# A change to a kernel

A Trainium2 kernel in raw Bass for eight cores. Each change is traced through the code before it is run; then its result is given, and at the end why.

## The reference

~~~python
import jax, jax.numpy as jnp
from jax import lax
import numpy as np
D_MODEL = 1024
BATCH = 8
SEQ = 2048
DEPTH = 1
DEC_BATCH = 128
DEC_SEQ = 8
PAST_LEN = 16384
PAGE_SIZE = 128
D_A = D_MODEL
D_B = D_MODEL
K_A = 3
K_B = 31
PLE_DIM = 256
EPS = 1e-6
LN_EPS = 1e-5
SPLITS = [D_A, 2 * D_A, 3 * D_A, 4 * D_A,
          4 * D_A + D_B, 4 * D_A + 2 * D_B, 4 * D_A + 3 * D_B,
          4 * D_A + 3 * D_B + D_MODEL]
D_IN = 4 * D_A + 3 * D_B + 2 * D_MODEL
kernel_name = "hybrid_shortconv_conformer_conv_decoder_step"
def _rmsnorm(x, g):
    xf = x.astype(jnp.float32)
    y = xf * lax.rsqrt(jnp.mean(xf * xf, axis=-1, keepdims=True) + EPS)
    return (y * g.astype(jnp.float32)).astype(x.dtype)
def _layernorm(x, g, b):
    xf = x.astype(jnp.float32)
    mu = jnp.mean(xf, axis=-1, keepdims=True)
    xc = xf - mu
    var = jnp.mean(xc * xc, axis=-1, keepdims=True)
    y = xc * lax.rsqrt(var + LN_EPS) * g.astype(jnp.float32) + b.astype(jnp.float32)
    return y.astype(x.dtype)
def _causal_dwconv(x_ext, w):
    c = x_ext.shape[-1]
    return lax.conv_general_dilated(
        x_ext, w[:, None, :].astype(x_ext.dtype), window_strides=(1,), padding='VALID',
        dimension_numbers=('NWC', 'WIO', 'NWC'), feature_group_count=c)
def _layer(h, p, buf_a, buf_b, g_mix, w_in, w_conv_a, w_out_a, w_conv_b, b_conv_b,
           ln_g, ln_b, w_out_b, w_o, w_pe, g_ple, w_pg):
    u = _rmsnorm(h, g_mix)
    proj = jnp.einsum('ntd,de->nte', u, w_in)
    a_b, a_c, a_h, a_z, b_v, b_g, b_z, gate_a, gate_b = jnp.split(proj, SPLITS, axis=-1)
    s = a_c * a_h
    ext_a = jnp.concatenate([buf_a.astype(s.dtype), s], axis=1)
    ya = a_b * _causal_dwconv(ext_a, w_conv_a) * jax.nn.silu(a_z)
    ya = jnp.einsum('ntc,cd->ntd', ya, w_out_a)
    new_buf_a = ext_a[:, -(K_A - 1):]
    v = b_v * jax.nn.sigmoid(b_g)
    ext_b = jnp.concatenate([buf_b.astype(v.dtype), v], axis=1)
    c = _causal_dwconv(ext_b, w_conv_b) + b_conv_b
    yb = jax.nn.silu(_layernorm(c, ln_g, ln_b)) * jax.nn.silu(b_z)
    yb = jnp.einsum('ntc,cd->ntd', yb, w_out_b)
    new_buf_b = ext_b[:, -(K_B - 1):]
    m = jax.nn.sigmoid(gate_a) * ya + jax.nn.sigmoid(gate_b) * yb
    h = h + jnp.einsum('ntd,de->nte', m, w_o)
    pe = jnp.einsum('ntp,pd->ntd', p.astype(h.dtype), w_pe)
    pg = jax.nn.sigmoid(jnp.einsum('ntd,de->nte', _rmsnorm(h, g_ple), w_pg))
    h = h + pg * pe
    return h, new_buf_a, new_buf_b
def setup_inputs(seed: int = 0) -> dict:
    key = jax.random.key(seed)
    ks = jax.random.split(key, 24)
    f32 = jnp.float32
    def nrm(k, shape, scale):
        return jax.random.normal(k, shape, f32) * scale
    return {
        "x_prompt": nrm(ks[0], (BATCH, SEQ, D_MODEL), 1.0),
        "x_sample": nrm(ks[1], (DEC_BATCH, DEC_SEQ, D_MODEL), 1.0),
        "state_conv_a": nrm(ks[2], (DEPTH, DEC_BATCH, K_A - 1, D_A), 1.0),
        "state_conv_b": nrm(ks[3], (DEPTH, DEC_BATCH, K_B - 1, D_B), 0.5),
        "p_prompt": nrm(ks[4], (DEPTH, BATCH, SEQ, PLE_DIM), 1.0),
        "p_sample": nrm(ks[5], (DEPTH, DEC_BATCH, DEC_SEQ, PLE_DIM), 1.0),
        "g_mix": 1.0 + nrm(ks[6], (DEPTH, D_MODEL), 0.02),
        "w_in": nrm(ks[7], (DEPTH, D_MODEL, D_IN), D_MODEL ** -0.5),
        "w_conv_a": nrm(ks[8], (DEPTH, K_A, D_A), K_A ** -0.5),
        "w_out_a": nrm(ks[9], (DEPTH, D_A, D_MODEL), D_A ** -0.5),
        "w_conv_b": nrm(ks[10], (DEPTH, K_B, D_B), K_B ** -0.5),
        "b_conv_b": nrm(ks[11], (DEPTH, D_B), 0.02),
        "ln_g": 1.0 + nrm(ks[12], (DEPTH, D_B), 0.02),
        "ln_b": nrm(ks[13], (DEPTH, D_B), 0.02),
        "w_out_b": nrm(ks[14], (DEPTH, D_B, D_MODEL), D_B ** -0.5),
        "w_o": nrm(ks[15], (DEPTH, D_MODEL, D_MODEL), D_MODEL ** -0.5),
        "w_pe": nrm(ks[16], (DEPTH, PLE_DIM, D_MODEL), PLE_DIM ** -0.5),
        "g_ple": 1.0 + nrm(ks[17], (DEPTH, D_MODEL), 0.02),
        "w_pg": nrm(ks[18], (DEPTH, D_MODEL, D_MODEL), D_MODEL ** -0.5),
        "g_final": 1.0 + nrm(ks[19], (D_MODEL,), 0.02),
    }
def reference(x_prompt, x_sample, state_conv_a, state_conv_b, p_prompt, p_sample,
              g_mix, w_in, w_conv_a, w_out_a, w_conv_b, b_conv_b, ln_g, ln_b,
              w_out_b, w_o, w_pe, g_ple, w_pg, g_final):
    n_p = x_prompt.shape[0]
    hp, hs = x_prompt, x_sample
    na_p, nb_p, na_s, nb_s = [], [], [], []
    for i in range(DEPTH):
        lw = (g_mix[i], w_in[i], w_conv_a[i], w_out_a[i], w_conv_b[i], b_conv_b[i],
              ln_g[i], ln_b[i], w_out_b[i], w_o[i], w_pe[i], g_ple[i], w_pg[i])
        za = jnp.zeros((n_p, K_A - 1, D_A), hp.dtype)
        zb = jnp.zeros((n_p, K_B - 1, D_B), hp.dtype)
        hp, ba, bb = _layer(hp, p_prompt[i], za, zb, *lw)
        na_p.append(ba)
        nb_p.append(bb)
        hs, sa, sb = _layer(hs, p_sample[i], state_conv_a[i], state_conv_b[i], *lw)
        na_s.append(sa)
        nb_s.append(sb)
    y_prompt = _rmsnorm(hp, g_final)
    y_sample = _rmsnorm(hs, g_final)
    return (y_prompt, y_sample, jnp.stack(na_p), jnp.stack(nb_p), jnp.stack(na_s), jnp.stack(nb_s))
~~~

## The kernel

This version passes the check below. Parts that the changes do not touch are left out, as marked.

~~~python
import contextlib
import itertools
import numpy as np
import concourse.bass as bass
import concourse.mybir as mybir
from concourse.bass_utils import run_bass_kernel_spmd
F32 = mybir.dt.float32
BF16 = mybir.dt.bfloat16
AF = mybir.ActivationFunctionType
ALU = mybir.AluOpType
D = 1024
NCH = 8
KB = 31
EPS = 1e-6
LN_EPS = 1e-5
NTOK = 2176
V_GMIX, V_GPLE, V_BCONV, V_LNG, V_LNB = 0, 8, 16, 24, 32
V_WCA = 40
NV = 64
NPH = 8
NBL = 256
NQ = 8
NLAG = 5
NWIN = 336
CHUNKS = [(0, 512), (512, 512), (1024, 512), (1536, 512), (2048, 128)]
class Sched:
    def __init__(self, nc):
        self.nc = nc
        self.ops = []
        self.last_writer = {}
        self.readers = {}
        self.chan_count = {}
        self.inherit = {}
    def alias(self, new, old):
        got = set()
        for r in old:
            w = self.last_writer.get(r)
            if w is not None:
                got.add(w)
            got.update(self.readers.get(r, {}).values())
            got |= self.inherit.get(r, set())
        for r in new:
            self.inherit[r] = self.inherit.get(r, set()) | got
    def add(self, eng, fn, reads=(), writes=(), dma=None):
        idx = len(self.ops)
        chan = eng if dma is None else ("dma", dma)
        deps = set()
        raw = set()
        for r in reads:
            w = self.last_writer.get(r)
            if w is not None:
                deps.add(w)
                raw.add(w)
        for r in writes:
            deps |= self.inherit.pop(r, set())
            w = self.last_writer.get(r)
            if w is not None:
                deps.add(w)
            for rd in self.readers.get(r, {}).values():
                deps.add(rd)
        keep = set()
        for d in deps:
            o = self.ops[d]
            if o["chan"] == eng and dma is None:
                if eng == "pe":
                    continue
            keep.add(d)
        for r in reads:
            self.readers.setdefault(r, {})[chan] = idx
        for r in writes:
            self.last_writer[r] = idx
            self.readers[r] = {}
        seq = None
        if dma is not None:
            seq = self.chan_count.get(chan, 0) + 1
            self.chan_count[chan] = seq
        self.ops.append(dict(eng=eng, chan=chan, fn=fn, deps=keep, dma=dma, seq=seq,
                             signal=dma is not None))
        for d in keep:
            self.ops[d]["signal"] = True
        return idx
    def emit(self, final_wait_eng="sp"):
# ... lines 83 to 85 left out
        for o in ops:
            if o["dma"] is None and o["signal"]:
                cnt[o["chan"]] = cnt.get(o["chan"], 0) + 1
                o["seq"] = cnt[o["chan"]]
# ... lines 90 to 93 left out
        with contextlib.ExitStack() as st:
            sems = {}
            for c in chans:
                nm = "s_" + (c if isinstance(c, str) else "d_" + str(c[1]))
                sems[c] = st.enter_context(nc.semaphore(nm))
            block = st.enter_context(nc.Block())
            final = {}
            for o in ops:
                if o["dma"] is not None:
                    final[o["chan"]] = o["seq"] * 16
            def run(engname, e):
                waited = {}
                for o in ops:
# ... lines 107 to 109 left out
                    for d in o["deps"]:
                        od = ops[d]
                        v = od["seq"] * (16 if od["dma"] is not None else 1)
                        if v > need.get(od["chan"], 0):
                            need[od["chan"]] = v
# ... lines 115 to 120 left out
                    if o["signal"]:
                        ins.then_inc(sems[o["chan"]], 16 if o["dma"] is not None else 1)
                if engname == final_wait_eng:
                    for c, v in final.items():
# ... lines 125 to 127 left out
            def _(e):
                run("pe", e)
            @block.scalar
            def _(e):
                run("act", e)
            @block.vector
            def _(e):
                run("dve", e)
            @block.gpsimd
            def _(e):
                run("pool", e)
            @block.sync
            def _(e):
                run("sp", e)
def build_program():
    nc = bass.Bass("TRN2", target_bir_lowering=False)
    def din(name, shape):
        return nc.dram_tensor(name, shape, F32, kind="ExternalInput").ap()
    def dout(name, shape):
        return nc.dram_tensor(name, shape, F32, kind="ExternalOutput").ap()
# ... lines 148 to 161 left out
    gfin_d = din("gfin", [128, D])
    gple_d = din("gple", [128, D])
    ident_d = din("ident", [128, 128])
    y_d = dout("y", [NTOK, D])
    ncap_d = dout("nca_p", [128, NCH * 2])
    ncbp_d = dout("ncb_p", [128, NCH * 32])
    ncas_d = dout("nca_s", [128, NCH * 32])
    ncbs_new_d = dout("ncb_s_new", [128, NCH * 128])
    ncbs_hist_d = dout("ncb_s_hist", [352, D])
    vd = [nc.dram_tensor(f"vd{j}", [128, 2048], BF16, kind="Internal").ap() for j in range(NCH)]
    vsd = [nc.dram_tensor(f"vsd{j}", [128, 128], BF16, kind="Internal").ap() for j in range(NCH)]
    csd = [nc.dram_tensor(f"csd{j}", [128, 128], F32, kind="Internal").ap() for j in range(NCH)]
    with contextlib.ExitStack() as st:
        BASE = 16512
        SIZE = 229344 - BASE
        st.enter_context(nc.sbuf_tensor("arena", [128, SIZE - 64], mybir.dt.uint8))
        size_of = {F32: 4, BF16: 2}
        def at(name, shape, dt, off):
            n = size_of[dt]
            for s in shape[1:]:
                n *= s
            assert off % 32 == 0 and off + n <= SIZE - 64, (name, off, n)
            return nc.alloc_sbuf_tensor_at("t_" + name, shape, dt, offset=BASE + off)
        cur = [0]
        def take(n):
            o = cur[0]
            cur[0] += (n + 31) // 32 * 32
            return o
        def sb(name, shape, dt):
            n = size_of[dt]
            for s in shape[1:]:
                n *= s
            return at(name, shape, dt, take(n))
        o_uT = [take(8 * n * 2) for _, n in CHUNKS]
        uT = [at(f"uT{i}", [128, NCH, n], BF16, o_uT[i]) for i, (_, n) in enumerate(CHUNKS)]
        o_cb = take(NCH * NTOK * 4)
        cb = at("cb", [128, NCH, NTOK], F32, o_cb)
        cbb = cb.bitcast(BF16)
        vecs = sb("vecs", [128, NV], F32)
        idb = sb("idb", [128, 128], BF16)
        onesf = sb("onesf", [128, 128], F32)
        mask = sb("mask", [128, 128], BF16)
        mhalf = sb("mhalf", [128, 1], F32)
        epsc = sb("epsc", [128, 1], F32)
        o_hista = cur[0]
        hista = sb("hista", [128, NCH, 32], F32)
        ssq = sb("ssq", [128, 64], F32)
        msq = sb("msq", [128, 64], F32)
        rsd = sb("rsd", [128, 64], F32)
        vkeep = sb("vkeep", [128, NCH, 32], F32)
        vkeep_s = sb("vkeep_s", [128, NCH, 128], F32)
        skeep = sb("skeep", [128, NCH, 2], F32)
        skeep_s = sb("skeep_s", [128, NCH, 32], F32)
        o_acc = take(2 * NTOK * 4)
        accs = at("accs", [128, NTOK], F32, o_acc)
        accq = at("accq", [128, NTOK], F32, o_acc + NTOK * 4)
        wo_t = at("wo_t", [128, NCH, D], BF16, o_acc)
        NRING = 8
        o_ring = cur[0]
        GSLOT = 0
        ring = [sb(f"ring{i}", [128, NCH, 128], BF16) for i in range(NRING)]
        NTMP = 8
        tmp = [sb(f"tmp{i}", [128, 512], F32) for i in range(NTMP)]
        o_X = cur[0]
        tw = sb("tw", [128, NCH * NQ * NLAG, NPH], BF16)
        NVST = 4
        vrow = sb("vrow", [128, NVST * 512], BF16)
        vst = [vrow[:, 512 * i:512 * i + 512] for i in range(NVST)]
        v8 = [sb(f"v8{i}", [128, NQ, 340], BF16) for i in range(2)]
        NWP = 3
        Wp = [sb(f"Wp{i}", [128, 4 * NLAG, 128], BF16) for i in range(NWP)]
        NC8 = 4
        c8 = [sb(f"c8{i}", [128, 2, NBL], F32) for i in range(NC8)]
        c8s = [sb(f"c8s{i}", [128, NQ, 16], F32) for i in range(2)]
        vs8 = [sb(f"vs8{i}", [128, NQ, 16], BF16) for i in range(2)]
        EARLY = ["tw"] + [f"vst{i}" for i in range(NVST)] + [f"v80{c}" for c in "zph"] + [f"v80p{q}" for q in range(NQ)]
        MID = EARLY + [f"v81{c}" for c in "zph"] + [f"v81p{q}" for q in range(NQ)] + [f"Wp{i}" for i in range(NWP)]
        LATE = MID + [f"c8{i}" for i in range(NC8)] + [f"c8s{i}" for i in range(2)] + [f"vs8{i}" for i in range(2)]
        o_s2end = cur[0]
        cur[0] = o_X
        sx = sb("sx", [128, 10, NBL], F32)
        sxf = sx.rearrange("p a m -> p (a m)")
        sexts = sb("sexts", [128, 160], F32)
        bzh = sb("bzh", [128, 512], F32)
        SX_RES = [f"sx{si}" for si in range(4)] + ["sxh", "sextsh", "sextsn", "bzh"]
        assert cur[0] <= o_X + 5120 + 4096 + 5440
        o_ya = cur[0]
        yaT = sb("yaT", [128, NCH, NTOK], BF16)
        YA_RES = [f"ya{j}_{si}" for j in range(NCH) for si in range(5)]
        cur[0] = max(cur[0], o_s2end)
        o_r4 = o_cb + 4 * NTOK * 4
        NXS = 6
        xs1 = [at(f"x1{i}", [128, D], F32, o_r4 + 4096 * i) for i in range(NXS)]
        NXB = 4
        xb1 = [at(f"xb1{i}", [128, D], BF16, o_r4 + 4096 * NXS + 2048 * i) for i in range(NXB)]
        X1_RES = [f"x1{i}" for i in range(NXS)] + [f"xb1{i}" for i in range(NXB)]
        wpg_t = at("wpg_t", [128, NCH, D], BF16, o_uT[0])
        A = [at(f"A{i}", [128, D], F32, o) for i, o in enumerate((o_uT[2], o_uT[2] + 4096, o_ya))]
        xb = [at(f"xb{i}", [128, D], BF16, o_uT[3] + 2048 * i) for i in range(2)]
        u2T = [at(f"u2T{i}", [128, NCH, 128], BF16, o_uT[3] + 4096 + 2048 * i) for i in range(2)]
        xs = [at(f"xs{i}", [128, D], F32, o) for i, o in enumerate((o_X, o_X + 4096, o_ya + 4096))]
        wpe_t = at("wpe_t", [128, 2, D], BF16, o_X + 8192)
        gple = at("gple", [128, D], F32, o_ring + 2048 * GSLOT)
        B = [at(f"B{i}", [128, D], F32, o_ya + 4096 * (2 + i)) for i in range(2)]
        yt = [at(f"yt{i}", [128, D], F32, o_ya + 4096 * (4 + i)) for i in range(2)]
        gfin = at("gfin", [128, D], F32, o_ya + 4096 * 6)
        pT = [at(f"pT{i}", [128, 2, 128], BF16, o_hista + 512 * i) for i in range(2)]
        ps = st.enter_context(nc.psum_tensor("ps", [128, 8, 512], F32))
        psb = ps.bitcast(BF16)
        S = Sched(nc)
        free_banks = list(range(8))
        def balloc():
            return free_banks.pop(0)
        def bfree(*bs):
            free_banks.extend(bs)
        def two(b0, b1, c0, c1, step=1):
            lo, hi = min(b0, b1), max(b0, b1)
            return ps[:, lo:hi + 1:hi - lo, c0:c1:step]
        def balloc2():
            age, lo = min((max(free_banks.index(b), free_banks.index(b + 1)), b) for b in free_banks if b + 1 in free_banks)
            free_banks.remove(lo)
            free_banks.remove(lo + 1)
            return lo, lo + 1
        tmp_ctr = [0]
        def talloc():
            k = tmp_ctr[0] % NTMP
            tmp_ctr[0] += 1
            return k
        SWQ = 6
        swq_ctr = [0]
        def swq():
            r = f"swq{swq_ctr[0] % SWQ}"
            swq_ctr[0] += 1
            return r
        def pdma(out, in_, reads, writes, key):
            S.add("pool", lambda e: e.dma_start(out=out, in_=in_), reads=reads, writes=list(writes) + [swq()], dma=key)
        def sdma(out, in_, reads, writes, key):
            S.add("sp", lambda e: e.dma_start(out=out, in_=in_), reads=reads, writes=writes, dma=key)
        WL, WG = [], []
        def add_group(srcs):
            WG.append(list(range(len(WL), len(WL) + len(srcs))))
            for sap in srcs:
                WL.append((sap, len(WG) - 1))
        def wcol(c0, j):
            return w_in[8 * c0 + j]
        for j in range(NCH):
            add_group([wcol(5, j), wcol(4, j)])
# ... lines 309 to 313 left out
        for job in late:
# ... lines 315 to 320 left out
            weave += group
        seen = set()
        for kind, j, si in weave:
            if (kind, j) not in seen:
                seen.add((kind, j))
                add_group([wcol(2, j), wcol(1, j), wcol(3, j), wcol(0, j)] if kind == "a" else [wcol(6, j)])
        for j in range(NCH):
            add_group([wcol(7, j), wcol(8, j), w_oa[j], w_ob[j]])
        ring_free = list(range(NRING))
        slot_of = {}
        wnext = [0]
        gnext = [0]
        def pump(maxn=8):
            n = 0
            while n < maxn and ring_free and wnext[0] < len(WL):
                t = wnext[0]
                wnext[0] += 1
                n += 1
                k = ring_free.pop(0)
                slot_of[t] = k
                pdma(ring[k].rearrange("p k m -> p (k m)"), WL[t][0], [], [f"ring{k}"], f"ring{k}")
        def wgroup():
            g = gnext[0]
            gnext[0] += 1
            assert all(t in slot_of for t in WG[g]), "weight tile not prefetched"
            return g, [slot_of[t] for t in WG[g]]
        def wdone(g):
            for t in WG[g]:
                ring_free.append(slot_of[t])
            pump()
        def mm8(b, k_ring, rhs_fn, rhs_res_fn, n):
            for k in range(NCH):
                S.add("pe", lambda e, k=k: e.matmul(ps[:, b, 0:n], lhsT=ring[k_ring][:, k, :], rhs=rhs_fn(k),
                                                    start=(k == 0), stop=(k == NCH - 1)),
                      reads=[f"ring{k_ring}"] + rhs_res_fn(k), writes=[f"ps{b}"])
        def proj(b, k_ring, si, o=0, n=None):
            n = n or CHUNKS[si][1]
            res = [f"uT{t}" for t in range(4 * si + o // 128, 4 * si + (o + n) // 128)]
            mm8(b, k_ring, lambda k: uT[si][:, k, o:o + n], lambda k: res, n)
        stat_ctr = [0]
        def rms_stats(src_ap, src_res, junk_ap, junk_res):
            c = stat_ctr[0] % 64
            stat_ctr[0] += 1
            S.add("act", lambda e: e.activation(out=junk_ap, in_=src_ap, func=AF.Square, accum_out=ssq[:, c:c + 1]),
                  reads=src_res, writes=list(junk_res) + [f"ssq{c}"])
            S.add("pool", lambda e: e.tensor_scalar(out=msq[:, c:c + 1], in0=ssq[:, c:c + 1], scalar1=1.0 / D,
                                                    scalar2=EPS, op0=ALU.mult, op1=ALU.add),
                  reads=[f"ssq{c}"], writes=[f"msq{c}"])
            S.add("pool", lambda e: e.tensor_tensor(out=rsd[:, c:c + 1], in0=msq[:, c:c + 1], in1=mhalf[:, 0:1],
                                                    op=ALU.pow),
                  reads=[f"msq{c}", "mhalf"], writes=[f"rsd{c}"])
            return rsd[:, c:c + 1], f"rsd{c}"
        def vcol(off, j):
            return vecs[:, off + j:off + j + 1]
        TILES = [16] + list(range(16))
        def s1_load(i, reads=()):
            t = TILES[i]
            sdma(xs1[i % NXS][:], x_d[128 * t:128 * t + 128, :], reads, [f"x1{i % NXS}"], f"x1{i % NXS}")
# ... lines 379 to 389 left out
        def s1_a1(i):
            if i < len(TILES):
                xq, bq = i % NXS, i % NXB
                s1st[i] = rms_stats(xs1[xq][:], [f"x1{xq}"], xb1[bq][:], [f"xb1{bq}"])
        def s1_a2(i):
            if i >= len(TILES):
                return
            xq, bq = i % NXS, i % NXB
            rs_ap, rs_res = s1st[i]
            S.add("act", lambda e: e.activation(out=xb1[bq][:], in_=xs1[xq][:], func=AF.Copy, scale=rs_ap),
                  reads=[f"x1{xq}", rs_res], writes=[f"xb1{bq}"])
            if i + NXS < len(TILES):
                s1_load(i + NXS)
        def s1_b(i):
# ... lines 404 to 407 left out
            for k in range(NCH):
                S.add("pe", lambda e, k=k: e.transpose(out=psb[:, b, k * 128:(k + 1) * 128],
                                                       in_=xb1[bq][:, k * 128:(k + 1) * 128], identity=idb[:]),
                      reads=[f"xb1{bq}", "idb"], writes=[f"ps{b}"])
            S.add("dve", lambda e: e.tensor_tensor(
                out=uT[si][:, :, o:o + 128], in0=psb[:, b, :].rearrange("p (k t) -> p k t", t=128),
                in1=vecs[:, V_GMIX:V_GMIX + 8].unsqueeze(2).to_broadcast([128, NCH, 128]), op=ALU.mult),
                reads=[f"ps{b}", "vecs"], writes=[f"uT{t}"])
            bfree(b)
        vst_ctr = [0]
        vst_of = {}
        s2w = {}
        def vsd_store(j):
            pdma(vsd[j], vkeep_s[:, j, :], [f"vkeep_s{j}"], [f"vsd{j}"], f"vsd{j % 4}")
        def s2_proj(j, si, o=0, n=None):
            off, full = CHUNKS[si]
# ... lines 424 to 451 left out
            else:
                S.add("dve", lambda e: e.tensor_tensor(out=vkeep_s[:, j, :], in0=ps[:, bv, 0:n], in1=tmp[tg][:, 0:n],
                                                       op=ALU.mult),
                      reads=[f"ps{bv}", f"tmp{tg}"], writes=[f"vkeep_s{j}"])
                if j >= 4:
                    vsd_store(j)
            bfree(bg, bv)
        def conv_load(j):
            s = j % 2
            pdma(v8[s][:, :, 260:340], h8_d[j], [], [f"v8{s}h"], f"v8{s}h")
            if j < 7:
                sdma(v8[s][:, :, 4:260], vd[j].rearrange("c (a m) -> (c a) m", m=NBL).rearrange("(q r) m -> r q m", r=128),
                     [f"vd{j}_{si}" for si in range(4)], [f"v8{s}p"], f"v8{s}p")
            else:
                for q in range(NQ):
                    sdma(v8[s][:, q, 4:260], vrow[16 * q:16 * q + 16, :].rearrange("c (a m) -> c a m", m=NBL),
                         [f"vst{i}" for i in range(NVST)], [f"v8{s}p"] if q == 0 else [f"v8{s}p{q}"], f"v8{s}p{q}")
        def vs_load(j):
            s = j % 2
            sdma(vs8[s][:], vsd[j].rearrange("c (a m) -> (c a) m", m=16).rearrange("(q r) m -> r q m", r=128),
                 [f"vsd{j}"], [f"vs8{s}"], f"vs8{s}")
        def conv_samples(j):
            s = j % 2
            S.add("dve", lambda e: e.tensor_copy(out=v8[s][:, :, 264:340:5], in_=vs8[s][:]),
                  reads=[f"vs8{s}"], writes=[f"v8{s}h"])
            if j + 2 < NCH:
                vs_pend.append(j + 2)
        def w_build(j, hh):
            w = (2 * j + hh) % NWP
            c0 = (j * NQ + 4 * hh) * NLAG
            S.add("dve", lambda e: e.tensor_tensor(
                out=Wp[w].rearrange("p a (c b) -> p a c b", b=NPH),
                in0=mask.rearrange("p (c b) -> p c b", b=NPH).unsqueeze(1).to_broadcast([128, 4 * NLAG, 16, NPH]),
                in1=tw[:, c0:c0 + 4 * NLAG, :].unsqueeze(2).to_broadcast([128, 4 * NLAG, 16, NPH]), op=ALU.mult),
                reads=["tw", "mask"], writes=[f"Wp{w}"])
        c8_ctr = [0]
        def conv_half(j, hh):
            s, w = j % 2, (2 * j + hh) % NWP
            for pr in range(2):
                b0, b1 = balloc2()
                for u, b in enumerate((b0, b1)):
                    qq = 2 * pr + u
                    q = 4 * hh + qq
# ... lines 495 to 516 left out
        def w_next(k):
            if NWP <= k < 2 * NCH:
                w_build(k // 2, k % 2)
        def conv_back(j):
            sdma(cb[:, j, 2048:NTOK], csd[j], [f"csd{j}"], [f"c{j}_4"], f"cbs{j % 2}")
        def crow(j, si):
            return [f"c{j}_4"] if si == 4 else [f"cq{j}_{q}" for q in range(NQ)]
        def acc_s(j):
            for a, b, sis in ((0, 1024, (0, 1)), (1024, NTOK, (2, 3, 4))):
                if j == 0:
                    S.add("dve", lambda e, a=a, b=b: e.tensor_scalar(
                        out=accs[:, a:b], in0=cb[:, j, a:b], scalar1=vcol(V_BCONV, j), scalar2=None, op0=ALU.add),
                        reads=sum((crow(j, si) for si in sis), ["vecs"]), writes=[f"accs{si}" for si in sis])
                else:
                    S.add("dve", lambda e, a=a, b=b: e.scalar_tensor_tensor(
                        out=accs[:, a:b], in0=cb[:, j, a:b], scalar=vcol(V_BCONV, j), in1=accs[:, a:b],
                        op0=ALU.add, op1=ALU.add),
                        reads=sum((crow(j, si) for si in sis), ["vecs"]) + [f"accs{si}" for si in sis],
                        writes=[f"accs{si}" for si in sis])
        def acc_q(j):
            for si, (off, n) in enumerate(CHUNKS):
                if j == 0:
                    S.add("act", lambda e, off=off, n=n: e.activation(
# ... lines 540 to 549 left out
        def acc(j):
            acc_s(j)
            acc_q(j)
        def ln_stats():
            for si, (off, n) in enumerate(CHUNKS):
                b1, b2 = balloc(), balloc()
                for b, a, nm in ((b1, accs, "accs"), (b2, accq, "accq")):
# ... lines 557 to 570 left out
                bfree(b1, b2)
            for si, (off, n) in enumerate(CHUNKS):
                S.add("act", lambda e, off=off, n=n: e.activation(
                    out=accq[:, off:off + n], in_=accq[:, off:off + n], func=AF.Ln, bias=epsc[:, 0:1]),
                    reads=[f"accq{si}", "epsc"], writes=[f"accq{si}"])
                S.add("act", lambda e, off=off, n=n: e.activation(
                    out=accq[:, off:off + n], in_=accq[:, off:off + n], func=AF.Exp, scale=-0.5),
                    reads=[f"accq{si}"], writes=[f"accq{si}"])
            for si, (off, n) in enumerate(CHUNKS):
                S.add("dve", lambda e, off=off, n=n: e.scalar_tensor_tensor(
                    out=accs[:, off:off + n], in0=accs[:, off:off + n], scalar=-1.0, in1=accq[:, off:off + n],
# ... lines 582 to 679 left out
        def s5_job(j, si):
            off, n = CHUNKS[si]
            if j not in s5w:
                s5w[j] = wgroup()
            g, (kga, kgb, ka, kbb) = s5w[j]
            pga, pgb, pya, pyb = [balloc() for _ in range(4)]
            proj(pga, kga, si)
            proj(pgb, kgb, si)
            mm8(pya, ka, lambda k: yaT[:, k, off:off + n], lambda k: [f"ya{k}_{si}"], n)
            mm8(pyb, kbb, lambda k: cbb[:, k, 2 * off:2 * off + n], lambda k: [f"yb{k}_{si}"], n)
            if si == 4:
                wdone(g)
            ta, tb = talloc(), talloc()
            for p, t in ((pga, ta), (pgb, tb)):
                S.add("act", lambda e, p=p, t=t: e.activation(out=tmp[t][:, 0:n], in_=ps[:, p, 0:n], func=AF.Sigmoid),
                      reads=[f"ps{p}"], writes=[f"tmp{t}"])
            for p, t in ((pya, ta), (pyb, tb)):
                S.add("dve", lambda e, p=p, t=t: e.tensor_tensor(out=tmp[t][:, 0:n], in0=ps[:, p, 0:n],
                                                                 in1=tmp[t][:, 0:n], op=ALU.mult),
                      reads=[f"ps{p}", f"tmp{t}"], writes=[f"tmp{t}"])
            S.add("dve", lambda e: e.tensor_tensor(
                out=cbb[:, j, 2 * off + n:2 * off + 2 * n], in0=tmp[ta][:, 0:n], in1=tmp[tb][:, 0:n], op=ALU.add),
                reads=[f"tmp{ta}", f"tmp{tb}", f"cr{j}_{si}"], writes=[f"m{j}_{si}"])
            bfree(pga, pgb, pya, pyb)
        s6 = {}
        def s6_x(t):
            q = t % 3
            sdma(xs[q][:], x_d[128 * t:128 * t + 128, :], [], [f"xs{q}"], f"xs{q}")
        def s6_p(t):
            pdma(pT[t % 2][:], pT_d[:, :, 128 * t:128 * t + 128], [], [f"pT{t % 2}"], f"pT{t % 2}")
        def s6_A(t):
            si = 4 if t == 16 else t // 4
            o, n = CHUNKS[si]
            mcol = 2 * o + n + 128 * t - o
            q, x = t % 3, t % 2
            b0, b1 = balloc2()
            for h, b in enumerate((b0, b1)):
                for k in range(NCH):
                    S.add("pe", lambda e, h=h, b=b, k=k: e.matmul(
                        ps[:, b, :], lhsT=cbb[:, k, mcol:mcol + 128], rhs=wo_t[:, k, 512 * h:512 * h + 512],
                        start=(k == 0), stop=(k == NCH - 1)),
                        reads=[f"m{k}_{si}", f"wo{k // 4}"], writes=[f"ps{b}"])
            S.add("dve", lambda e: e.tensor_tensor(
                out=A[q].rearrange("p (h d) -> p h d", h=2), in0=two(b0, b1, 0, 512),
                in1=xs[q].rearrange("p (h d) -> p h d", h=2), op=ALU.add),
                reads=[f"ps{b0}", f"ps{b1}", f"xs{q}"], writes=[f"A{q}"])
            bfree(b0, b1)
            S.add("dve", lambda e: e.tensor_tensor(out=xb[x][:], in0=A[q][:], in1=gple[:], op=ALU.mult),
                  reads=[f"A{q}", "gple"], writes=[f"xb{x}"])
            s6[t] = rms_stats(A[q][:], [f"A{q}"], xs[q][:], [f"xs{q}"])
        def s6_B(t):
            x = t % 2
            for k in range(NCH):
                S.add("sp", lambda e, k=k: e.dma_start_transpose(out=u2T[x][:, k, :], in_=xb[x][:, k * 128:(k + 1) * 128]),
                      reads=[f"xb{x}"], writes=[f"u2T{x}_{k}"], dma=f"u2T{x}_{k}")
        def s6_Cpe(t):
            x = t % 2
            g0, g1 = balloc2()
            e0, e1 = balloc2()
            for h, b in enumerate((g0, g1)):
                for k in range(NCH):
                    S.add("pe", lambda e, h=h, b=b, k=k: e.matmul(
                        ps[:, b, :], lhsT=u2T[x][:, k, :], rhs=wpg_t[:, k, 512 * h:512 * h + 512],
                        start=(k == 0), stop=(k == NCH - 1)),
                        reads=[f"u2T{x}_{k}", f"wpg{k // 4}"], writes=[f"ps{b}"])
            for h, b in enumerate((e0, e1)):
                for k in range(2):
                    S.add("pe", lambda e, h=h, b=b, k=k: e.matmul(
                        ps[:, b, :], lhsT=pT[x][:, k, :], rhs=wpe_t[:, k, 512 * h:512 * h + 512],
                        start=(k == 0), stop=(k == 1)),
                        reads=[f"pT{x}", "wpe"], writes=[f"ps{b}"])
            rs_ap, rs_res = s6[t]
            S.add("act", lambda e: e.activation(out=B[x].rearrange("p (h d) -> p h d", h=2), in_=two(g0, g1, 0, 512),
                                                func=AF.Sigmoid, scale=rs_ap),
                  reads=[f"ps{g0}", f"ps{g1}", rs_res], writes=[f"B{x}"])
            bfree(g0, g1)
            return e0, e1
        def s6_Cend(t, eb):
            e0, e1 = eb
            x, q = t % 2, t % 3
            bv = B[x].rearrange("p (h d) -> p h d", h=2)
            S.add("dve", lambda e: e.tensor_tensor(out=bv, in0=two(e0, e1, 0, 512), in1=bv, op=ALU.mult),
                  reads=[f"ps{e0}", f"ps{e1}", f"B{x}"], writes=[f"B{x}"])
            bfree(e0, e1)
            S.add("dve", lambda e: e.tensor_tensor(out=B[x][:], in0=B[x][:], in1=A[q][:], op=ALU.add),
                  reads=[f"B{x}", f"A{q}"], writes=[f"B{x}"])
            s6["y", t] = rms_stats(B[x][:], [f"B{x}"], yt[x][:], [f"yt{x}"])
        def s6_out(t):
            x = t % 2
            rs_ap, rs_res = s6["y", t]
            S.add("dve", lambda e: e.scalar_tensor_tensor(out=yt[x][:], in0=B[x][:], scalar=rs_ap, in1=gfin[:],
                                                          op0=ALU.mult, op1=ALU.mult),
                  reads=[f"B{x}", rs_res, "gfin"], writes=[f"yt{x}"])
            sdma(y_d[128 * t:128 * t + 128, :], yt[x][:], [f"yt{x}"], [], f"yt{x}")
        def s6_last(t):
            x, q = t % 2, t % 3
            gb, eb = balloc2(), balloc2()
            rs_ap, rs_res = s6[t]
            for h, b in enumerate(eb):
                for k in range(2):
                    S.add("pe", lambda e, h=h, b=b, k=k: e.matmul(
                        ps[:, b, :], lhsT=pT[x][:, k, :], rhs=wpe_t[:, k, 512 * h:512 * h + 512],
                        start=(k == 0), stop=(k == 1)),
                        reads=[f"pT{x}", "wpe"], writes=[f"ps{b}"])
            for h, b in enumerate(gb):
                for k in range(NCH):
                    S.add("pe", lambda e, h=h, b=b, k=k: e.matmul(
                        ps[:, b, :], lhsT=u2T[x][:, k, :], rhs=wpg_t[:, k, 512 * h:512 * h + 512],
                        start=(k == 0), stop=(k == NCH - 1)),
                        reads=[f"u2T{x}_{k}", f"wpg{k // 4}"], writes=[f"ps{b}"])
            c = stat_ctr[0] % 64
            stat_ctr[0] += 2
            for h in range(2):
                hs = slice(512 * h, 512 * h + 512)
                S.add("act", lambda e, h=h, hs=hs: e.activation(out=B[x][:, hs], in_=ps[:, gb[h], :], func=AF.Sigmoid,
                                                                scale=rs_ap),
                      reads=[f"ps{gb[h]}", rs_res], writes=[f"B{x}h{h}"])
                S.add("dve", lambda e, h=h, hs=hs: e.tensor_tensor(out=B[x][:, hs], in0=ps[:, eb[h], :], in1=B[x][:, hs],
                                                                   op=ALU.mult),
                      reads=[f"ps{eb[h]}", f"B{x}h{h}"], writes=[f"B{x}h{h}"])
                S.add("dve", lambda e, h=h, hs=hs: e.tensor_tensor(out=B[x][:, hs], in0=B[x][:, hs], in1=A[q][:, hs],
                                                                   op=ALU.add),
                      reads=[f"B{x}h{h}", f"A{q}"], writes=[f"B{x}h{h}"])
                S.add("act", lambda e, h=h, hs=hs: e.activation(out=yt[x][:, hs], in_=B[x][:, hs], func=AF.Square,
                                                                accum_out=ssq[:, c + h:c + h + 1]),
                      reads=[f"B{x}h{h}"], writes=[f"yt{x}h{h}", f"ssq{c + h}"])
            S.add("pool", lambda e: e.tensor_scalar(out=msq[:, c:c + 1], in0=ssq[:, c:c + 1], scalar1=1.0 / D,
                                                    scalar2=EPS, op0=ALU.mult, op1=ALU.add),
                  reads=[f"ssq{c}"], writes=[f"msq{c}"])
            S.add("pool", lambda e: e.tensor_scalar(out=msq[:, c + 1:c + 2], in0=ssq[:, c + 1:c + 2], scalar1=1.0 / D,
                                                    scalar2=msq[:, c:c + 1], op0=ALU.mult, op1=ALU.add),
                  reads=[f"ssq{c + 1}", f"msq{c}"], writes=[f"msq{c + 1}"])
            S.add("pool", lambda e: e.tensor_tensor(out=rsd[:, c:c + 1], in0=msq[:, c + 1:c + 2], in1=mhalf[:, 0:1],
                                                    op=ALU.pow),
                  reads=[f"msq{c + 1}", "mhalf"], writes=[f"rsd{c}"])
            for h in range(2):
                hs = slice(512 * h, 512 * h + 512)
                S.add("dve", lambda e, hs=hs: e.scalar_tensor_tensor(
                    out=yt[x][:, hs], in0=B[x][:, hs], scalar=rsd[:, c:c + 1], in1=gfin[:, hs], op0=ALU.mult, op1=ALU.mult),
                    reads=[f"B{x}h{h}", f"rsd{c}", "gfin", f"yt{x}h{h}"], writes=[f"yt{x}h{h}"])
                sdma(y_d[128 * t:128 * t + 128, hs], yt[x][:, hs], [f"yt{x}h{h}"], [], f"yl{h}")
            bfree(*gb, *eb)
        s1_a1(0)
        s1_a2(0)
        pump(2)
        s1_load(3, ["ring3"])
        s1_load(4, ["ring5"])
        s1_load(5, ["ring5"])
        s1_b(0)
        nxt = [1]
        s1_a1(1)
        def s1_step():
            i = nxt[0]
            if i < len(TILES):
                nxt[0] += 1
                s1_b(i)
                s1_a2(i + 1)
                s1_a1(i + 2)
        def piece(j, i):
            if i == 0:
                s2_proj(j, 4)
            else:
                s2_proj(j, 0, 128 * (i - 1), 128)
        FIRST = [(0, 0), (s1_b, 1), (1, 0), (0, 1), (1, 1), (s1_a1, 2), (2, 0), (s1_a2, 2), (2, 1), (s1_b, 2),
# ... lines 844 to 852 left out
        PIECES = [(0, 256, 128, (0, 1, 0, 0)), (0, 384, 128, (1, 0, 1, 0))]
        PIECES += [(c, o, 256, (1, 0, 1, 0)) for c in (1, 2, 3) for o in (0, 256)]
        builds = [(0, 0), (0, 1), (1, 0)]
        for p, (si, o, n, prep) in enumerate(PIECES):
            for j in range(4):
                s2_proj(j, si, o, n)
# ... lines 859 to 873 left out
            if p == 2:
# ... lines 875 to 878 left out
                sdma(hista[:], sa_d, [], ["hista"], "hista")
        S.alias([f"cq{q}_{g}" for q in range(4, 8) for g in range(NQ)] + [f"c{q}_4" for q in range(4, 8)], X1_RES)
        jobs = [(j, si) for j in range(4, 8) for si in (4, 0, 1, 2, 3)]
        halves = [(j, h) for j in range(NCH) for h in range(2)]
        POS = [2, 3, 4, 5, 6, 7, 8, 9, 11, 13, 16, 18]
# ... lines 884 to 886 left out
        def half():
            k = hk[0]
            j, h = halves[k]
            hk[0] += 1
            conv_half(j, h)
            if h == 0 and j >= 1:
                conv_back(j - 1)
            if h == 1 and j + 2 < NCH:
                pend.append(j + 2)
        def half_end(k):
            w_next(k + NWP)
            j, h = halves[k]
            if h == 1 and j >= 2:
                acc_s(j - 2)
            if h == 0 and j >= 3:
                acc_q(j - 3)
        owed = []
        for i, (j, si) in enumerate(jobs):
            for c in range(6):
                if POS[2 * c] - (c > 0) == i:
# ... lines 907 to 923 left out
        for _ in range(2):
            half()
            half_end(hk[0] - 1)
        S.alias(SX_RES, EARLY)
        S.add("pool", lambda e: e.memset(sx[:, 0:2, 0:1], 0.0), writes=["sxh"])
        s3_job(0, 3)
        conv_samples(7)
        for _ in range(2):
            half()
            half_end(hk[0] - 1)
        S.alias([f"ya{j}_{si}" for j in range(5) for si in range(5)], MID)
        S.alias([f"ya{j}_{si}" for j in range(5, 8) for si in range(5)], LATE)
        s3_job(0, 0)
        conv_back(7)
# ... lines 938 to 940 left out
        s3_job(0, 2)
        s3_job(0, 4)
        s3_job(1, 3)
        acc(7)
        s3_job(1, 0)
        s3_job(1, 1)
        ln_stats()
        s3_job(1, 2)
        s3_job(1, 4)
        sdma(ncbp_d, vkeep.rearrange("p a b -> p (a b)"), [f"vkeep{j}" for j in range(NCH)], [], "o_ncbp")
        sdma(ncbs_new_d, vkeep_s.rearrange("p a b -> p (a b)"), [f"vkeep_s{j}" for j in range(NCH)], ["vkdone"], "o_ncbs")
        todo = weave[10:]
        for i, (kind, j, si) in enumerate(todo):
            if kind == "a":
                for nx in itertools.takewhile(lambda w: w[0] == "b", todo[i + 1:]):
                    s4_pre(*nx[1:])
                s3_job(j, si)
            else:
                s4_job(j, si)
        sdma(ncap_d, skeep.rearrange("p a b -> p (a b)"), [f"skeep{j}" for j in range(NCH)], [], "o_ncap")
        sdma(ncas_d, skeep_s.rearrange("p a b -> p (a b)"), [f"skeep_s{j}" for j in range(NCH)], [], "o_ncas")
        sdma(ncbs_hist_d, sbh_d, [], [], "o_hist")
        ACC = [f"acc{c}{si}" for c in "sq" for si in range(5)]
        S.alias(["wo0", "wo1"], ACC)
        S.alias(["wpe", "xs0", "xs1"], SX_RES)
        S.alias(["pT0", "pT1"], ["hista"])
        for j in range(NCH - 1):
            for si in range(5):
                s5_job(j, si)
            if j in (0, 1):
                pdma(wo_t[:, 4 * j:4 * j + 4, :], w_o[:, 4 * j:4 * j + 4, :], [], [f"wo{j}"], f"wo{j}")
            if j == 2:
                pdma(wpe_t[:], w_pe, [], ["wpe"], "wpe")
            if j == 5:
                s6_x(0)
                s6_x(1)
                s6_p(0)
                s6_p(1)
        j = NCH - 1
        s5_job(j, 0)
        s5_job(j, 1)
        S.alias(["wpg0", "wpg1"], [f"uT{t}" for t in range(8)])
        for h in range(2):
            pdma(wpg_t[:, 4 * h:4 * h + 4, :], w_pg[:, 4 * h:4 * h + 4, :], [], [f"wpg{h}"], f"wpg{h}")
        print(sorted(ring_free))
        S.alias(["gple"], [f"ring{GSLOT}", f"ring{GSLOT + 1}"])
        sdma(gple[:], gple_d, [], ["gple"], "gple")
        s5_job(j, 2)
        S.alias(["A0", "A1"], [f"uT{t}" for t in range(8, 12)])
        s5_job(j, 3)
        S.alias(["xb0", "xb1"] + [f"u2T{x}_{k}" for x in range(2) for k in range(NCH)], [f"uT{t}" for t in range(12, 16)])
        s6_A(0)
        s5_job(j, 4)
        S.alias(["A2", "xs2", "B0", "B1", "yt0", "yt1", "gfin"], YA_RES)
        sdma(gfin[:], gfin_d, [], ["gfin"], "gfin")
        s6_x(2)
        s6_A(1)
        s6_B(0)
        NT = NTOK // 128
        for t in range(NT - 1):
            eb = s6_Cpe(t)
            if t + 2 < NT:
                s6_p(t + 2)
            if t + 1 < NT:
                s6_B(t + 1)
            s6_Cend(t, eb)
            if t + 2 < NT:
                s6_A(t + 2)
            if t + 3 < NT:
                s6_x(t + 3)
            s6_out(t)
        x = (NT - 1) % 2
        S.alias([f"B{x}h0", f"B{x}h1"], [f"B{x}"])
        S.alias([f"yt{x}h0", f"yt{x}h1"], [f"yt{x}"])
        s6_last(NT - 1)
        S.emit()
    return nc
_CACHE = {}
def kernel(x_prompt, x_sample, state_conv_a, state_conv_b, p_prompt, p_sample,
           g_mix, w_in, w_conv_a, w_out_a, w_conv_b, b_conv_b, ln_g, ln_b,
           w_out_b, w_o, w_pe, g_ple, w_pg, g_final):
    f = lambda a: np.ascontiguousarray(np.asarray(a, dtype=np.float32))
    NC = 8
    def fm(v):
        return f(v).reshape(8, 128).T
    vecs = np.zeros((128, NV), np.float32)
    vecs[:, V_GMIX:V_GMIX + 8] = fm(g_mix[0])
    vecs[:, V_GPLE:V_GPLE + 8] = fm(g_ple[0])
    vecs[:, V_BCONV:V_BCONV + 8] = fm(b_conv_b[0])
    vecs[:, V_LNG:V_LNG + 8] = fm(ln_g[0])
    vecs[:, V_LNB:V_LNB + 8] = fm(ln_b[0])
    vecs[:, V_WCA:V_WCA + 24] = f(w_conv_a[0]).reshape(3, 8, 128).transpose(2, 1, 0).reshape(128, 24)
    bylag = np.zeros((D, 7 + 40), np.float32)
    bylag[:, 7:7 + KB] = f(w_conv_b[0])[::-1].T
    tw = np.zeros((NCH * NQ, 16, NPH, NLAG * NPH), np.float32)
    for a in range(NPH):
        tw[:, :, a, :] = bylag[:, 7 - a:47 - a].reshape(NCH * NQ, 16, NLAG * NPH)
    tw = f(tw.reshape(NCH * NQ, 128, NLAG * NPH).transpose(1, 0, 2).reshape(128, -1))
    mask = f(np.repeat(np.repeat(np.eye(16, dtype=np.float32), NPH, axis=0), NPH, axis=1))
    gfin = np.ascontiguousarray(np.broadcast_to(f(g_final)[None, :], (128, D)))
    gple = np.ascontiguousarray(np.broadcast_to(f(g_ple[0])[None, :], (128, D)))
    ident = np.eye(128, dtype=np.float32)
    def cols(w):
        n = w.shape[1] // 128
        return f(f(w).reshape(8, 128, n, 128).transpose(2, 1, 0, 3).reshape(n, 128, D))
    def rows(w):
        return f(f(w).reshape(-1, 128, D).transpose(1, 0, 2))
    shared = dict(w_in=cols(w_in[0]), w_oa=cols(w_out_a[0]), w_ob=cols(w_out_b[0]), w_o=rows(w_o[0]),
                  w_pg=rows(w_pg[0]), w_pe=rows(w_pe[0]), tw=tw, mask=mask, vecs=vecs, gfin=gfin, gple=gple, ident=ident)
    def phases(a):
        return f(a).reshape(NBL, NPH, -1).transpose(1, 0, 2).reshape(NPH * NBL, -1)
    x_prompt, x_sample = f(x_prompt), f(x_sample)
    p_prompt, p_sample = f(p_prompt[0]), f(p_sample[0])
    sa, sbuf = f(state_conv_a[0]), f(state_conv_b[0])
    in_maps = []
# ... lines 1056 to 1073 left out
    R = res.results
    def unphase(y):
        return y.reshape(NPH, NBL, D).transpose(1, 0, 2).reshape(NPH * NBL, D)
# ... lines 1077 to 1091 left out
~~~

## The check

Each version is built for the chip and then run in the instruction-level simulator with its race detector on. The run must end, and the outputs must be finite and agree with the reference within bounds. A version can fail by a data race, a semaphore race, a deadlock, NaN or inf, wrong values, a read of memory that it has not written, or a refusal by the build. The simulator fills memory that was never written with NaN and refuses most reads of bytes that still belong to an earlier tile.

## Change 1, to the kernel above

~~~diff
--- before.py
+++ after.py
@@ -209,6 +209,7 @@
         msq = sb("msq", [128, 64], F32)
         rsd = sb("rsd", [128, 64], F32)
         vkeep = sb("vkeep", [128, NCH, 32], F32)
+        o_vks = cur[0]
         vkeep_s = sb("vkeep_s", [128, NCH, 128], F32)
         skeep = sb("skeep", [128, NCH, 2], F32)
         skeep_s = sb("skeep_s", [128, NCH, 32], F32)
@@ -218,7 +219,6 @@
         wo_t = at("wo_t", [128, NCH, D], BF16, o_acc)
         NRING = 8
         o_ring = cur[0]
-        GSLOT = 0
         ring = [sb(f"ring{i}", [128, NCH, 128], BF16) for i in range(NRING)]
         NTMP = 8
         tmp = [sb(f"tmp{i}", [128, 512], F32) for i in range(NTMP)]
@@ -257,11 +257,11 @@
         X1_RES = [f"x1{i}" for i in range(NXS)] + [f"xb1{i}" for i in range(NXB)]
         wpg_t = at("wpg_t", [128, NCH, D], BF16, o_uT[0])
         A = [at(f"A{i}", [128, D], F32, o) for i, o in enumerate((o_uT[2], o_uT[2] + 4096, o_ya))]
-        xb = [at(f"xb{i}", [128, D], BF16, o_uT[3] + 2048 * i) for i in range(2)]
-        u2T = [at(f"u2T{i}", [128, NCH, 128], BF16, o_uT[3] + 4096 + 2048 * i) for i in range(2)]
+        gple = at("gple", [128, D], F32, o_ring)
+        xb = [at(f"xb{i}", [128, D], BF16, o_ring + 2048 * (3 + i)) for i in range(2)]
+        u2T = [at(f"u2T{i}", [128, NCH, 128], BF16, o_vks + 2048 * i) for i in range(2)]
         xs = [at(f"xs{i}", [128, D], F32, o) for i, o in enumerate((o_X, o_X + 4096, o_ya + 4096))]
         wpe_t = at("wpe_t", [128, 2, D], BF16, o_X + 8192)
-        gple = at("gple", [128, D], F32, o_ring + 2048 * GSLOT)
         B = [at(f"B{i}", [128, D], F32, o_ya + 4096 * (2 + i)) for i in range(2)]
         yt = [at(f"yt{i}", [128, D], F32, o_ya + 4096 * (4 + i)) for i in range(2)]
         gfin = at("gfin", [128, D], F32, o_ya + 4096 * 6)
@@ -726,12 +726,9 @@
             bfree(b0, b1)
             S.add("dve", lambda e: e.tensor_tensor(out=xb[x][:], in0=A[q][:], in1=gple[:], op=ALU.mult),
                   reads=[f"A{q}", "gple"], writes=[f"xb{x}"])
+            S.add("sp", lambda e: e.dma_start_transpose(out=u2T[x][:], in_=xb[x][:]),
+                  reads=[f"xb{x}"], writes=[f"u2T{x}"], dma=f"u2T{x}")
             s6[t] = rms_stats(A[q][:], [f"A{q}"], xs[q][:], [f"xs{q}"])
-        def s6_B(t):
-            x = t % 2
-            for k in range(NCH):
-                S.add("sp", lambda e, k=k: e.dma_start_transpose(out=u2T[x][:, k, :], in_=xb[x][:, k * 128:(k + 1) * 128]),
-                      reads=[f"xb{x}"], writes=[f"u2T{x}_{k}"], dma=f"u2T{x}_{k}")
         def s6_Cpe(t):
             x = t % 2
             g0, g1 = balloc2()
@@ -741,7 +738,7 @@
                     S.add("pe", lambda e, h=h, b=b, k=k: e.matmul(
                         ps[:, b, :], lhsT=u2T[x][:, k, :], rhs=wpg_t[:, k, 512 * h:512 * h + 512],
                         start=(k == 0), stop=(k == NCH - 1)),
-                        reads=[f"u2T{x}_{k}", f"wpg{k // 4}"], writes=[f"ps{b}"])
+                        reads=[f"u2T{x}", f"wpg{k // 4}"], writes=[f"ps{b}"])
             for h, b in enumerate((e0, e1)):
                 for k in range(2):
                     S.add("pe", lambda e, h=h, b=b, k=k: e.matmul(
@@ -786,7 +783,7 @@
                     S.add("pe", lambda e, h=h, b=b, k=k: e.matmul(
                         ps[:, b, :], lhsT=u2T[x][:, k, :], rhs=wpg_t[:, k, 512 * h:512 * h + 512],
                         start=(k == 0), stop=(k == NCH - 1)),
-                        reads=[f"u2T{x}_{k}", f"wpg{k // 4}"], writes=[f"ps{b}"])
+                        reads=[f"u2T{x}", f"wpg{k // 4}"], writes=[f"ps{b}"])
             c = stat_ctr[0] % 64
             stat_ctr[0] += 2
             for h in range(2):
@@ -982,32 +979,32 @@
         S.alias(["wpg0", "wpg1"], [f"uT{t}" for t in range(8)])
         for h in range(2):
             pdma(wpg_t[:, 4 * h:4 * h + 4, :], w_pg[:, 4 * h:4 * h + 4, :], [], [f"wpg{h}"], f"wpg{h}")
-        print(sorted(ring_free))
-        S.alias(["gple"], [f"ring{GSLOT}", f"ring{GSLOT + 1}"])
+        assert {0, 1, 3, 4} <= set(ring_free)
+        S.alias(["gple"], ["ring0", "ring1"])
+        S.alias(["xb0"], ["ring3"])
+        S.alias(["xb1"], ["ring4"])
+        S.alias(["u2T0", "u2T1"], ["vkdone"] + [f"vkeep_s{i}" for i in range(NCH)])
         sdma(gple[:], gple_d, [], ["gple"], "gple")
         s5_job(j, 2)
         S.alias(["A0", "A1"], [f"uT{t}" for t in range(8, 12)])
+        s6_A(0)
         s5_job(j, 3)
-        S.alias(["xb0", "xb1"] + [f"u2T{x}_{k}" for x in range(2) for k in range(NCH)], [f"uT{t}" for t in range(12, 16)])
-        s6_A(0)
+        s6_A(1)
         s5_job(j, 4)
         S.alias(["A2", "xs2", "B0", "B1", "yt0", "yt1", "gfin"], YA_RES)
         sdma(gfin[:], gfin_d, [], ["gfin"], "gfin")
         s6_x(2)
-        s6_A(1)
-        s6_B(0)
         NT = NTOK // 128
         for t in range(NT - 1):
             eb = s6_Cpe(t)
             if t + 2 < NT:
                 s6_p(t + 2)
-            if t + 1 < NT:
-                s6_B(t + 1)
             s6_Cend(t, eb)
-            if t + 2 < NT:
+            if t + 3 < NT:
                 s6_A(t + 2)
-            if t + 3 < NT:
                 s6_x(t + 3)
+            if t + 3 == NT - 1:
+                s6_A(t + 3)
             s6_out(t)
         x = (NT - 1) % 2
         S.alias([f"B{x}h0", f"B{x}h1"], [f"B{x}"])
~~~

### Trace

1. The diff, in order.
 - `o_vks = cur[0]` names the offset of `vkeep_s`.
 - `GSLOT` goes; `gple` stays at `o_ring`.
 - `xb[0]`, `xb[1]` move from `o_uT[3]` to `o_ring + 2048 * (3 + i)`; `u2T[0]`, `u2T[1]` move to `o_vks + 2048 * i`.
 - `s6_B` goes; its eight transposes per tile become one `dma_start_transpose(out=u2T[x][:], in_=xb[x][:])` inside `s6_A`, under the single name `u2T{x}`.
 - `s6_Cpe` and `s6_last` now read `u2T{x}`.
 - The print becomes an assert on `ring_free`; new aliases cover `xb0`, `xb1`, `u2T0`, `u2T1`.
 - `s6_A(0)` moves before `s5_job(7, 3)`, and `s6_A(1)` before `s5_job(7, 4)`.
 - The loop calls `s6_A(t + 2)` only if `t + 3 < NT`, and adds `s6_A(t + 3)` when `t + 3 == NT - 1`.

2. Sizes. `vkeep_s` is 8 * 128 * 4 = 4096 bytes per partition. Each `u2T` is 8 * 128 * 2 = 2048, so the two fill 4096 exactly and leave `skeep` alone. Each ring slot is 2048 bytes, so `xb[0]` is exactly ring3, `xb[1]` exactly ring4, and `gple` (4096) is ring0 and ring1. Nothing new is taken from the arena.

3. Could old `vkeep_s` readers still be running when the first transpose lands? The output DMA `sdma(ncbs_new_d, ...)` reads `vkeep_s{j}` and writes `vkdone`; `vsd_store` reads `vkeep_s{j}`. `alias` collects the last writer, all later readers and the inherited set of each of these names. The transpose of tile 0 writes `u2T0` and so pops that set, and tile 1 does the same for `u2T1`. The printed accesses are covered.

4. Ring slots. Are 0, 1, 3, 4 free at the assert? By then group 6 of the last stage has been released by `wdone` and nothing remains in `WL`, so exactly four slots are free. Which four depends on the weave order, whose lines are partly left out. The old `gple` already sat on 0 and 1. If the assert holds, `alias(["xb0"], ["ring3"])` carries the weight load and the PE readers of that slot, and `s5_job(7, ...)` uses the other four. The printed lines do not contradict the assert.

5. The transpose operand. The Trainium skill's DMA page requires an HWDGE queue, a 2-byte dtype, a partition count that is a multiple of 16, 32-byte alignment and an SBUF destination. Here the queue is `sp`, the dtype BF16, 128 partitions, and all offsets are multiples of 32. The output is [128, 8, 128] and the input [128, 1024], the same 131072 elements, with the block index in the middle. Whether the builder maps this as eight 128-column blocks is not stated by the Trainium skill. It remains a small doubt. All transposes are issued from one engine, so the warning about two transposing streams does not apply.

6. Early `s6_A(0)`. It reads `m{k}_0`, last written by `s5_job(7, 0)`, and `wo0`, `wo1`, `xs0`, `gple`. `A[0]` lies on `o_uT[2]`; chunk 2 is last read in `s5_job(7, 2)`, and the alias `A0, A1` on `uT8..uT11` comes after that job and before the call. `s6_A(1)` also uses `m{k}_0`, `A[1]` and `xs1`, loaded at j == 5. Between jobs all eight banks are back in `free_banks`, so `balloc2` finds a pair.

7. Steady loop, slots x = t % 2 and q = t % 3. At t = 0: `s6_Cpe(0)` reads `u2T0`, then `s6_Cend(0)`, then `s6_A(2)` writes `xb0` and transposes into `u2T0`. The read of tile 0 comes first in program order, and the write waits for it as a reader dependency. `s6_x(3)` then reloads `xs0`, last used by `s6_A(0)`. At t = 7: `s6_Cpe(7)` reads `u2T1`, then `s6_A(9)` writes `u2T1`. The pattern holds only because tile t + 2 is transposed after `s6_Cpe(t)`.

8. The tail, NT = 17, loop t = 0 .. 15.
 - t = 12: `s6_Cpe(12)` reads `u2T0`; 15 < 17, so `s6_A(14)` puts tile 14 in `u2T0`; `s6_x(15)`; 15 == 16 is false.
 - t = 13: `s6_Cpe(13)` reads `u2T1`; `s6_A(15)` puts tile 15 in `u2T1`; `s6_x(16)` loads `xs1`; now `t + 3 == NT - 1` holds, so `s6_A(16)` runs.
 - t = 14: `s6_Cpe(14)` runs; 17 < 17 is false.
 - t = 15: `s6_Cpe(15)` runs; then `s6_last(16)`.
 Is each slot free for the pulled-forward `s6_A(16)`? `A[1]` was last used by tile 13, whose `s6_Cend(13)` precedes it: fine. `xs1` is loaded just before and tracked: fine. `xb0` held tile 14, already read by that tile's transpose: fine.

9. `u2T0` is the remaining one. It was filled with tile 14 at t = 12, and its only consumer is `s6_Cpe(14)`, at t = 14. `s6_A(16)` at t = 13 now includes the transpose and has x = 0, so it writes tile 16 into `u2T[0]` in between. In the old code the transpose was a separate `s6_B(16)`, issued at t = 15 after `s6_Cpe(14)`; merging it into `s6_A` removed that separation. In `Sched`, `s6_Cpe(14)` reads `u2T0` with `last_writer` equal to tile 16's transpose, so its matmuls wait for that DMA and then read tile 16's data.

10. What kind of fault is that? The second transpose is ordered behind the first by the WAW dependency and by the `xb0` chain, and the matmul is ordered behind the second. Every pair is ordered, so no race arises; the bytes are written and finite, and no wait becomes circular. `s6_Cpe(14)` forms its gate from tile 16's values with tile 14's scale `s6[14]`, and multiplies tile 14's `pe`. Rows 1792 to 1919 of `y` receive a sigmoid of unrelated logits on every core. With logits of order one, the gate is off by about 0.3 against a `pe` of order one, far above BF16 noise.

11. Others in the tail: `pT[0]` for tile 16 is loaded by `s6_p(16)` at t = 14 after `s6_Cpe(14)`, and `s6_last` reads `u2T0` with tile 16 still there; both are right. `rms_stats` columns are distinct.

12. Weighing: the `u2T0` overwrite is certain on every schedule and produces finite, ordered, wrong rows for tile 14. The unseen ring order could only stop the build earlier, and the printed lines give no ground for that. The forecast is disagreement with the reference in `y_prompt`.

Verdict before the run: it gives wrong values (chance of passing: 5 in 100).

### Result

The version gave wrong values.

~~~text
output 0 (8, 2048, 1024): relative error 6.184e-02 (under 2e-2 is asked for); farthest at (2, 295, 824): -3.891965627670288 for -1.4174671173095703
output 1 (128, 8, 1024): relative error 2.310e-03 (under 2e-2 is asked for); farthest at (44, 1, 859): -1.5029226541519165 for -1.4890964031219482
output 2 (1, 8, 2, 1024): relative error 4.092e-03 (under 2e-2 is asked for); farthest at (0, 1, 0, 1005): -1.4969334602355957 for -1.4698083400726318
output 3 (1, 8, 30, 1024): relative error 3.099e-03 (under 2e-2 is asked for); farthest at (0, 7, 2, 204): -0.43616485595703125 for -0.4470009505748749
output 4 (1, 128, 2, 1024): relative error 4.070e-03 (under 2e-2 is asked for); farthest at (0, 95, 0, 641): -3.1159751415252686 for -3.154474973678589
output 5 (1, 128, 30, 1024): relative error 1.687e-03 (under 2e-2 is asked for); farthest at (0, 43, 26, 610): 1.9063576459884644 for 1.894466757774353
~~~

## Trying a fix

Step 9 found this fault. Only output 0 fails, at 6.184e-02; token 295 is 36 * 8 + 7, thus row 7 * 256 + 36 = 1828, inside tile 14. A repair must issue `s6_A(16)` after `s6_Cpe(14)`, the last reader of tile 14's `u2T0`.

~~~diff
--- before.py
+++ after.py
@@ -1004,6 +1004,6 @@
                 s6_A(t + 2)
                 s6_x(t + 3)
-            if t + 3 == NT - 1:
-                s6_A(t + 3)
+            if t + 2 == NT - 1:
+                s6_A(t + 2)
             s6_out(t)
         x = (NT - 1) % 2
~~~

At t = 14 the matmuls of `s6_Cpe(14)` are already recorded as readers of `u2T0`, so tile 16's transpose waits for them. `xs1` was loaded at t = 13, `A[1]` was last read by `s6_Cend(13)`, and all eight banks are free after `s6_Cend(14)`. Tile 16 is still built once, before `s6_last(16)`. The other five outputs already agree, so a second fault could only hide inside output 0, which is unlikely. Chance of passing: 95 in 100.

The patched version passed the check.

The run confirms that, with `s6_A(16)` at t = 14, output 0 agrees; the patched version was not run on a chip. It cures the fault. It also gives up the earlier place of `s6_A(16)` at t = 13, so the matmuls and vector work of tile 16 follow those of `s6_Cpe(14)` and `s6_Cend(14)` in their queues, an order that the `u2T0` slot asks only of the transpose. The try's "A repair must issue `s6_A(16)` after `s6_Cpe(14)`" is too strong: with two `u2T` slots, only the transpose has to follow that read, so splitting it out of `s6_A` for tile 16 is another place to mend.

## Why change 1 failed

The rule comes from the code: `last_writer` orders accesses in program order by slot name and does not know which tile a consumer meant. With two `u2T` slots, the transpose of tile t + 2 has to be issued after `s6_Cpe(t)`. Before the change the separate `s6_B` kept that order, also in the tail. A chip would be harmed too, because the code's own waits impose the wrong order; not run.

The trace in hindsight. The forecast was right, by the true cause. Step 9 decided it, after step 8 had laid out the tail. The farthest point in the message, row 1828, lies in the row range of step 10; the message does not list the other rows. Two doubts are settled for the simulator: the three-dimensional transpose output of step 5, since the patched version passed with it unchanged, and the assert on slots 0, 1, 3, 4 of step 4, which rested on partly left-out weave lines. The gate error "about 0.3" in step 10 was an estimate that no run isolates. No second fault was named, and the pass of the patched version shows none.

To carry over. When a producer is merged into a routine that is called earlier than the producer was issued, in a loop's steady part or in its tail, count for each buffer it writes, with that buffer's own modulus, whether the previous tile in the slot has been consumed in program order. A dependency tracker keyed by slot name will order the early overwrite without objecting.
